# A change to a kernel

A Trainium2 kernel in raw Bass. Each change is traced through the code before it is run; then its result is given, and at the end why.

## The inputs

From the reference program:

~~~python
D_MODEL = 1024
BATCH = 1
SEQ = 256
DEPTH = 1
N_MIXERS = 2
N_ATTN_LAYERS = (DEPTH + N_MIXERS - 1) // N_MIXERS
N_FOURIER_LAYERS = DEPTH // N_MIXERS
N_DIFF_HEADS = 8
DIFF_HEAD_DIM = D_MODEL // N_DIFF_HEADS // 2
DIFF_V_DIM = 2 * DIFF_HEAD_DIM
Q_BLOCK = 128
N_FOURIER_GROUPS = 4
FOURIER_GROUP_DIM = D_MODEL // N_FOURIER_GROUPS
N_EXPERT_GROUPS = 4
EXPERTS_PER_GROUP = 4
N_EXPERTS = N_EXPERT_GROUPS * EXPERTS_PER_GROUP
EXPERT_TOP_K = 2
D_EXPERT = D_MODEL // 2
N_ADA = 6
ADA_INIT_SCALE = 0.5
EPS = 1e-6
N_ATTN_HEADS = 8
ATTN_HEAD_DIM = 64
KV_LATENT = 256
N_IDX_HEADS = 8
IDX_HEAD_DIM = 32
TOPK_MAX = 256
N_RWKV_HEADS = 8
RWKV_HEAD_DIM = 64
DECAY_LORA = 64
AAA_LORA = 64
GATE_LORA = 160
N_GROUPS = 4
EXPERTS_PER_GROUP_2 = 8
N_EXPERTS_2 = N_GROUPS * EXPERTS_PER_GROUP_2
D_EXPERT_2 = 512
TOP_K_EXPERTS = 2
NORM_EPS = 1e-6
GN_EPS = 64e-5
ATTN_W = N_ATTN_HEADS * ATTN_HEAD_DIM
RWKV_W = N_RWKV_HEADS * RWKV_HEAD_DIM
IDX_Q_W = N_IDX_HEADS * IDX_HEAD_DIM
def setup_inputs(seed=0):
    out = dict(first_inputs(seed))
    for name, value in second_inputs(seed + 1).items():
        if name != "x":
            out[name + "_2"] = value
    return out
def setup_inputs(seed=0):
    import zlib
    import numpy as np
    out = dict(_drawn_inputs(seed))
    spreads = {}
    factors = {'norm_mix': 6.666,
     'norm_ffn': 4.158,
     'attn_lam_q1': 3.155,
     'attn_lam_k1': 102.712,
     'attn_lam_q2': 6.639,
     'attn_lam_k2': 8.0,
     'attn_subln': 4.716,
     'router_group_b': 8.0,
     'router_expert_b': 7.964,
     'mix_norm_g_2': 4.313,
     'kv_norm_g_2': 28.621,
     'q_norm_g_2': 30.375,
     'k_norm_g_2': 32.938,
     'rwkv_w2_2': 5.41,
     'rwkv_a0_2': 7.459,
     'rwkv_k_k_2': 200.0,
     'rwkv_k_a_2': 8.0,
     'rwkv_ln_w_2': 200.0,
     'rwkv_ln_b_2': 197.439,
     'moe_norm_g_2': 14.388,
     'router_expert_bias_2': 32.474,
     'rwkv_w0_2': 2.686}
    for name, (base, spread) in spreads.items():
        noise = np.random.default_rng([zlib.crc32(name.encode()), seed]).standard_normal(out[name].shape)
        drawn = base * np.exp(spread * noise) if base else spread * noise
        out[name] = __import__('jax').numpy.asarray(drawn.astype(out[name].dtype))
    for name, factor in factors.items():
        out[name] = (out[name] * factor).astype(out[name].dtype)
    return out
~~~

## The kernel

This version passes the check below. Parts that the changes do not touch are left out, as marked.

~~~python
import math
from contextlib import ExitStack
import numpy as np
import concourse.bass as bass
from concourse import mybir
F32 = mybir.dt.float32
I32 = mybir.dt.int32
ALU = mybir.AluOpType
ACT = mybir.ActivationFunctionType
X = mybir.AxisListType.X
P = 128
S = 256
D = 1024
NT = S // P
KC = D // P
EPS = 1e-6
CELL = 4096
# ... lines 18 to 32 left out
def build(nc, inp, out, debug=None, until=99):
    ctx = ExitStack()
    with ctx:
        def sb(name, cols, dt=F32, parts=P):
            return ctx.enter_context(nc.sbuf_tensor(name, [parts, cols], dt))
        sems = {}
        def sem(name):
# ... lines 40 to 46 stand in the diff
                "p2_loaded1", "p2_loaded2", "p2_loaded3", "branch_loaded0", "branch_loaded1", "out_loaded0"}
        def give_back():
            old = sorted(n for n in sems if n not in KEPT)
            nc.clear_and_free_semaphores([sems.pop(n) for n in old])
# ... lines 51 to 58 left out
        v_step = chain(nc.vector, "v_chain")
        p_step = chain(nc.gpsimd, "p_chain")
# ... lines 61 to 63 left out
        tmp = sb("tmp", CELL)
        x_sb = sb("x_sb", NT * D)
        xn_sb = sb("xn_sb", NT * D)
# ... lines 67 to 69 left out
        ones = sb("ones", P)
        before = sb("before", P)
# ... lines 72 to 87 left out
        x3 = x_sb[:, :].rearrange("p (t d) -> p t d", t=NT)
        xn3 = xn_sb[:, :].rearrange("p (t d) -> p t d", t=NT)
        hT = hT_sb[:, :].rearrange("p (c s) -> p c s", c=KC)
        g_b = gate_rows[:, :].rearrange("p (g d) -> p g d", g=2)
# ... lines 92 to 99 left out
        rowsA = tmp[:, 0:P]
        rowsB = tmp[:, P:2 * P]
        rowsC = tmp[0:16, 2 * P:3 * P]
# ... lines 103 to 105 left out
            return colsB[:, stB[name] + i:stB[name] + i + n]
        lam_in = tmp[:, 512:768].rearrange("p (v d) -> p v d", v=4)
        lam = small[:, 0:8]
        AW = 256
# ... lines 110 to 115 stand in the diff
                                                                        CELL + (i - 4) // 2 * 2 * CELL + (i % 2 + 1) * 2048]
            else:
                a = side[:, ada_turn(i) * 2048:(ada_turn(i) + 1) * 2048]
            return a.rearrange("p (c n) -> p c n", c=8)
        def ada_turn(i):
            return i if i < FIRST_ADA else (i - FIRST_ADA) % 3
        def ada_earlier(i):
            return 0 if i < FIRST_ADA else 1 + (i - FIRST_ADA) // 3
        def load_ada(sp, pieces_):
            for i in pieces_:
                if ada_earlier(i):
                    sp.wait_ge(sem(f"ada_used{ada_turn(i)}"), ada_earlier(i))
                sp.dma_start(side_slot(i), w_cols(inp["ada_w"][0], i * AW, (i + 1) * AW)).then_inc(
                    sem(f"ada_loaded{ada_turn(i)}"), 16)
        def ada_ready(eng, i):
            eng.wait_ge(sem(f"ada_loaded{ada_turn(i)}"), 16 * (ada_earlier(i) + 1))
        ada_count = [0]
        def ada_op(v, i, k):
# ... lines 134 to 145 left out
            else:
                ins.then_inc(sem(f"ada_used{ada_turn(i)}"), 1)
# ... lines 148 to 171 left out
        def ada_wait(eng, n):
            last = {}
            for i in range(n):
                last[ada_turn(i)] = ada_earlier(i) + 1
            for slot, uses in last.items():
                eng.wait_ge(sem(f"ada_used{slot}"), uses)
        def ada_product(pe, i, bank):
            ada_ready(pe, i)
            for j in range(2):
                for k in range(KC):
                    last = pe.matmul(ps[bank][:, 2 * i + j:2 * i + j + 1], side_slot(i)[:, k, j * P:(j + 1) * P],
                                     cond[:, k:k + 1], start=(k == 0), stop=(k == KC - 1))
            last.then_inc(sem(f"ada_used{ada_turn(i)}"), 1)
        def ada_columns(pe, vecs, bank, name, chunks=None):
            for n, m in enumerate(vecs):
                for j in range(KC):
                    if chunks is None or n * KC + j in chunks:
                        last = pe.matmul(ps[bank][:, n * KC + j:n * KC + j + 1], acc[:, m * D + j * P:m * D + (j + 1) * P],
                                         ones[:, 0:1], start=True, stop=True)
            last.then_inc(sem(name), 1)
# ... lines 192 to 199 left out
        def rms_scalar(act, n, scr, ready):
            for t in range(NT):
                act.wait_ge(sem(ready[0]), ready[1 + t])
                act.activation(scr[:, t * D:(t + 1) * D], x3[:, t, :], ACT.Square,
                               accum_out=small[:, 8 + t:9 + t]).then_inc(sem("ssq"), 1)
            act.wait_ge(sem("ms_done"), n + 1)
            act.activation(small[:, 12:14], small[:, 10:12], ACT.Sqrt).then_inc(sem("root"), 1)
        def rms_vector(v, n, out3, weight=None, name="xn_ready"):
            v.wait_ge(sem("ssq"), NT * (n + 1))
            v.tensor_scalar(small[:, 10:12], small[:, 8:10], 1.0 / D, EPS, ALU.mult, ALU.add).then_inc(
                sem("ms_done"), 1)
            v.wait_ge(sem("root"), n + 1)
            v_step(v.reciprocal(small[:, 14:16], small[:, 12:14]))
            for t in range(NT):
                if weight is None:
                    ins = v.tensor_scalar(out3[:, t, :], x3[:, t, :], small[:, 14 + t:15 + t], None, ALU.mult)
                else:
                    ins = v.scalar_tensor_tensor(out3[:, t, :], x3[:, t, :], small[:, 14 + t:15 + t], weight,
                                                 ALU.mult, ALU.mult)
            ins.then_inc(sem(name), 1)
        def hT_tensor(pe, n):
            pe.wait_ge(sem("xn_ready"), n + 1)
            for c in range(KC):
                b = ps[4 + c // 2]
                for t in range(NT):
                    o = (c % 2) * S + t * P
                    last = pe.transpose(b[:, o:o + P], xn3[:, t, c * P:(c + 1) * P], ident[:, :])
                if c % 2:
                    last.then_inc(sem("hT_psum"), 1)
# ... lines 229 to 233 left out
        def hT_vector(v, n):
            for c in HT_VECTOR:
                v.wait_ge(sem("hT_psum"), 4 * n + c // 2 + 1)
                dst, src, scale, shift = hT_args(n, c)
                v.tensor_scalar(dst, src, scale, shift, ALU.mult, ALU.add).then_inc(sem("hT_done_v"), 1)
        def hT_scalar(act, n):
            act.wait_ge(sem("modc_ready"), (1, 2, 3, 4)[n])
            for c in HT_SCALAR:
                act.wait_ge(sem("hT_psum"), 4 * n + c // 2 + 1)
                dst, src, scale, shift = hT_args(n, c)
                act.activation(dst, src, ACT.Identity, scale=scale, bias=shift).then_inc(sem("hT_done_a"), 1)
        def hT_wait(eng, n, c=KC - 1):
            eng.wait_ge(sem("hT_done_v"), 4 * n + len([x for x in HT_VECTOR if x <= c]))
# ... lines 247 to 249 left out
        def router_tensor(pe, k, ne):
            pe.wait_ge(sem(f"router{k}"), 64 if k == 0 else 48)
            rw = tmp[:, 2048:2048 + KC * (4 + ne)].rearrange("p (c n) -> p c n", c=KC)
            for c in range(KC):
                hT_wait(pe, 2 * k + 1, c)
                for t in range(NT):
                    last = pe.matmul(ps[t][:, 0:4 + ne], hT[:, c, t * P:(t + 1) * P], rw[:, c, :],
# ... lines 257 to 262 left out
        MOE = [[inp["expert_w_gate"][0], inp["expert_w_up"][0], inp["expert_w_down"][0]],
# ... lines 264 to 266 left out
        def load_expert(sp, k, cells):
            for i in cells:
                sp.dma_start(expert_cell(i), MOE[k][i % 3][i // 3:i // 3 + 1, :, :].rearrange("o (c p) n -> p (o c) n", p=P)).then_inc(
                    sem(f"moe{k}_loaded{i}"), 16)
        with nc.Block() as block:
            @block.sync
            def _(sp):
# ... lines 274 to 277 left out
                sp.dma_start(x3, inp["x"][0].rearrange("(t p) d -> p t d", p=P)).then_inc(sem("x_loaded"), 16)
                load_ada(sp, range(1, 4))
                sp.wait_ge(sem("rows_zero"), 1)
# ... lines 281 to 300 left out
                for i, m in enumerate((2, 5)):
                    sp.dma_start(g_b[:, i, :], inp["ada_b"][0:1, m * D:(m + 1) * D].broadcast_to((P, D))).then_inc(
# ... lines 303 to 305 left out
            def _(pool):
                p_step(pool.memset(ident[:, :], 0.0))
                pool.affine_select(out=ident[:, :], in_=ident[:, :], compare_op=ALU.not_equal, fill=1.0, base=0,
                                   pattern=[[-1, P]], channel_multiplier=1).then_inc(sem("ident"), 1)
                pool.memset(tmp[:, 0:2 * P], 0.0).then_inc(sem("rows_zero"), 1)
                pool.wait_ge(sem("rows_zero"), 1)
                p_step(pool.memset(ones[:, :], 1.0))
                p_step(pool.memset(headones[:, :], 1.0))
                p_step(pool.affine_select(out=before[:, :], in_=ones[:, :], compare_op=ALU.is_gt, fill=0.0, base=0,
                                          pattern=[[1, P]], channel_multiplier=-1))
                p_step(pool.memset(headones[0:64, 64:128], 0.0))
                p_step(pool.memset(headones[64:128, 0:64], 0.0))
                pool.iota(slot_ids[:, :], pattern=[[1, SLOTS]], base=0, channel_multiplier=0,
                          allow_small_or_imprecise_dtypes=True).then_inc(sem("const"), 1)
            @block.tensor
            def _(pe):
                pe.wait_ge(sem("ident"), 1)
                pe.wait_ge(sem("c_loaded"), 32)
# ... lines 324 to 338 stand in the diff
                act.activation(cond[:, :], ps[2][:, 0:16], ACT.Sigmoid).then_inc(sem("sig_c"), 1)
                rms_scalar(act, 0, xn_sb, ("x_loaded", 16, 16))
            @block.vector
            def _(v):
# ... lines 343 to 353 stand in the diff
                v.wait_ge(sem("cols_done"), 2)
        H = 8
        U = H * NT
        qkT = tmp[:, :].rearrange("p (w h s) -> p w h s", w=2, h=H)
        v3 = xn3
# ... lines 359 to 374 left out
        with nc.Block() as block:
            @block.sync
            def _(sp):
                load_ada(sp, range(8, 12))
                load_attn(sp, (1, 3, 5))
                load_ada(sp, range(12, 24))
                sp.wait_ge(sem("v_psum"), H // 2)
                sp.dma_start(cell(4), w_cols(inp["attn_w_out"][0], 0, 512)).then_inc(sem("wo1_loaded0"), 16)
                load_expert(sp, 0, (0, 2))
                sp.wait_ge(sem("v_psum"), H)
                sp.dma_start(cell(5), w_cols(inp["attn_w_out"][0], 512, 1024)).then_inc(sem("wo1_loaded1"), 16)
                load_expert(sp, 0, (1, 3))
                ada_wait(sp, N_ADA_P)
                load_ada2(sp, range(3))
            @block.gpsimd
            def _(pool):
                for t in range(NT):
                    last = pool.iota(dist[t], pattern=[[-1, S]], base=t * P, channel_multiplier=1,
                                     allow_small_or_imprecise_dtypes=True)
                    last.then_inc(sem("dist"), 1)
            @block.tensor
            def _(pe):
# ... lines 397 to 447 left out
                for h in range(H + 1):
# ... lines 449 to 460 left out
                    else:
                        ada_wait(pe, 24)
# ... lines 463 to 473 left out
                    else:
                        ada_rows(pe, 5, 0, "g_psum")
                        ada_columns(pe, (3, 4), 2, "modc_psum")
# ... lines 477 to 479 left out
            def _(act):
# ... lines 481 to 517 left out
                        act.wait_ge(sem("v_psum"), h + 1)
                        act.activation(v3[:, :, h * P:(h + 1) * P], ps[7][:, 0:S].rearrange("p (t d) -> p t d", t=NT),
                                       ACT.Copy).then_inc(sem("v_out"), 1)
                square(U - 2)
# ... lines 522 to 528 stand in the diff
                for i in range(2):
                    v_step(v.tensor_tensor(lam_in[:, 2 * i, :], lam_in[:, 2 * i, :], lam_in[:, 2 * i + 1, :], ALU.mult))
                    ins = v.tensor_reduce(lam[:, i:i + 1], lam_in[:, 2 * i, :], X, ALU.add)
                ins.then_inc(sem("lam_sums"), 1)
# ... lines 533 to 585 left out
                v.wait_ge(sem("gb_loaded"), 32)
                for i in range(2):
                    v.wait_ge(sem("g_psum"), i + 1)
                    for n in range(2):
# ... lines 590 to 596 stand in the diff
            ne = be.shape[1]
            rw = tmp[:, 2048:2048 + KC * (NG + ne)].rearrange("p (c n) -> p c n", c=KC)
            sp.dma_start(rw[:, :, 0:NG], wg.rearrange("(c p) g -> p c g", p=P)).then_inc(sem(f"router{k}"), 16)
            sp.dma_start(rw[:, :, NG:], we.rearrange("(c p) g -> p c g", p=P)).then_inc(sem(f"router{k}"), 16)
            if bg is not None:
                sp.dma_start(tmp[:, 2400:2400 + NG], bg.broadcast_to((P, NG))).then_inc(sem(f"router{k}"), 16)
            sp.dma_start(tmp[:, 2400 + NG:2400 + NG + ne], be.broadcast_to((P, ne))).then_inc(sem(f"router{k}"), 16)
        oT = hT
        def residual(v, g, i, name):
            t, n = g // 2, g % 2
            v.wait_ge(sem(name), g + 1)
            y = tmp[:, g * 512:(g + 1) * 512]
            v_step(v.tensor_tensor(y, ps[g][:, :], g_b[:, i, n * 512:(n + 1) * 512], ALU.mult))
            xs = x3[:, t, n * 512:(n + 1) * 512]
            v.tensor_tensor(xs, xs, y, ALU.add).then_inc(sem(name + "_x"), 1)
        with nc.Block() as block:
            @block.sync
            def _(sp):
                load_router(sp, 0, inp["router_group_w"][0], inp["router_expert_w"][0].rearrange("d g e -> d (g e)"),
                            inp["router_group_b"], inp["router_expert_b"].rearrange("a g e -> a (g e)"))
                load_ada2(sp, range(3, ADA2_AHEAD))
                sp.wait_ge(sem("y1"), 4)
                load_expert(sp, 0, (4, 5))
# ... lines 620 to 640 left out
            def _(act):
                act.wait_ge(sem("o_ms"), 1)
                act.activation(st_a[:, 16:32], st_a[:, 0:16], ACT.Sqrt).then_inc(sem("o_root"), 1)
                rms_scalar(act, 1, xn_sb, ("y1_x", 2, 4))
                hT_scalar(act, 1)
            @block.vector
            def _(v):
# ... lines 648 to 663 left out
                rms_vector(v, 1, xn3)
                hT_vector(v, 1)
        def route(k, ne, has_bg):
            EP = ne // NG
            NR = NG + ne
            W_TAB = ROUNDS * ne + 2
            rw = tmp[:, 2048:2048 + KC * NR].rearrange("p (c n) -> p c n", c=KC)
            bias = tmp[:, 2400:2400 + NR]
# ... lines 672 to 675 left out
            def t2(*dims):
                n = int(np.prod(dims))
                a = tmp[:, at[0]:at[0] + n]
# ... lines 679 to 690 left out
            cnt, thr, rf = t2(ne), t2(4), t2(4)
            def per(a, n):
                return a.unsqueeze(2).broadcast_to((P, NT, n))
            with nc.Block() as block:
                @block.gpsimd
                def _(pool):
                    pool.iota(prio, pattern=[[-1, 8]], base=8, channel_multiplier=0,
                              allow_small_or_imprecise_dtypes=True).then_inc(sem("prio"), 1)
                @block.tensor
                def _(pe):
                    pe.wait_ge(sem("masked"), k + 1)
                    pe.matmul(ps[1][:, 0:ne], before[:, :], mask[:, 0, 0:ne], start=True, stop=True)
                    pe.matmul(ps[1][:, ne:2 * ne], ones[:, :], mask[:, 0, 0:ne], start=True, stop=False)
                    pe.matmul(ps[1][:, ne:2 * ne], before[:, :], mask[:, 1, 0:ne], start=False, stop=True)
                    pe.matmul(ps[1][:, 2 * ne:3 * ne], ones[:, :], mask[:, 0, 0:ne], start=True, stop=False)
                    pe.matmul(ps[1][:, 2 * ne:3 * ne], ones[:, :], mask[:, 1, 0:ne], start=False, stop=True).then_inc(
                        sem("places"), 1)
                @block.scalar
                def _(act):
                    act.wait_ge(sem("g_shifted"), k + 1)
                    act.activation(gs, gs, ACT.Exp).then_inc(sem("g_exp"), 1)
                    act.wait_ge(sem("d12"), k + 1)
                    act.activation(d12, d12, ACT.Exp).then_inc(sem("d12_exp"), 1)
                @block.vector
                def _(v):
# ... lines 716 to 754 left out
                    for dst, src in ((mask, em_), (gate, ew)):
                        ins = v.tensor_tensor(dst[:, :, 0:ne].rearrange("p t (g e) -> p t g e", g=NG),
                                              ohg.unsqueeze(3).broadcast_to((P, NT, NG, EP)),
                                              src.unsqueeze(2).broadcast_to((P, NT, NG, EP)), ALU.mult)
                        if dst is mask:
# ... lines 760 to 763 left out
                    for q in range(1, ROUNDS):
                        v.tensor_copy(mask[:, :, q * ne:(q + 1) * ne], mask[:, :, 0:ne])
                        v.tensor_copy(gate[:, :, q * ne:(q + 1) * ne], gate[:, :, 0:ne])
                    v.wait_ge(sem("places"), k + 1)
                    pp = ps[1][:, 0:NT * ne].rearrange("p (t n) -> p t n", t=NT)
                    for q in range(ROUNDS):
                        v.tensor_scalar(pos[:, :, q * ne:(q + 1) * ne], pp, -float(q * SLOTS), None, ALU.add)
                    v_step(v.tensor_reduce(cnt[:, 0:1], ps[1][:, 2 * ne:3 * ne], X, ALU.max))
                    for q in range(1, ROUNDS):
                        v_step(v.tensor_scalar(thr[:, q:q + 1], cnt[:, 0:1], float(q * SLOTS), None, ALU.is_gt))
# ... lines 774 to 780 stand in the diff
            mask = mask_t[:, 0:NT * W_TAB].rearrange("p (t n) -> p t n", t=NT)
            gate = gate_t[:, 0:NT * W_TAB].rearrange("p (t n) -> p t n", t=NT)
            xg = hT_sb[:, 0:1024].rearrange("p (c n) -> p c n", c=KC)
            outb = hT_sb[:, 1024:2048]
            hid = tmp[:, 0:FE]
            hidT = tmp[:, FE:2 * FE].rearrange("p (f n) -> p f n", f=FC)
            oh = tmp[:, 1024:1280].rearrange("p (t n) -> p t n", t=NT)
            ohw = tmp[:, 1280:1536].rearrange("p (t n) -> p t n", t=NT)
            pT = tmp[:, 1536:1792]
            zero = tmp[:, 1792:1792 + 512]
            y_ps, gate_ps, up_ps, out_ps = ps[0:4], ps[4], ps[5], ps[6:8]
            n = f"{k}"
            SPARE = {0: {0: 1}, 1: {0: 0, 1: 1}}[k]
            def odd(e, j, par):
                return par == 1 and j == 0 and e in SPARE
            def dst(e, j, par):
                if odd(e, j, par):
                    return side[:, SPARE[e] * CELL:(SPARE[e] + 1) * CELL].rearrange("p (c n) -> p c n", c=KC)
                return expert_cell(3 * e + j)
            def loaded(e, j, par):
                return sem(f"moe{n}_odd{e}" if odd(e, j, par) else f"moe{n}_loaded{3 * e + j}")
# ... lines 802 to 815 stand in the diff
                    if not ahead:
# ... lines 817 to 839 stand in the diff
                    def gather(half):
                        for c in range(4 * half, 4 * half + 4):
                            for t in range(NT):
                                last = pe.matmul((gate_ps, up_ps)[half][:, (c % 4) * P:(c % 4 + 1) * P],
                                                 xn3[:, t, c * P:(c + 1) * P], oh[:, t, :],
                                                 start=(t == 0), stop=(t == NT - 1))
                        last.then_inc(sem("gat_psum" + n), 1)
                    def project(j, bank, par):
                        for c in range(KC):
                            for e in range(2):
                                last = pe.matmul(bank[e * SLOTS:(e + 1) * SLOTS, :], xg[:, c, e * SLOTS:(e + 1) * SLOTS],
                                                 dst(e, j, par)[:, c, :], start=(c == 0), stop=(c == KC - 1))
                        return last
                    def down():
                        for h in range(2):
                            for f in range(FC):
                                for e in range(2):
                                    last = pe.matmul(out_ps[h][e * SLOTS:(e + 1) * SLOTS, :],
                                                     hidT[:, f, e * SLOTS:(e + 1) * SLOTS],
                                                     dst(e, 2, 0)[:, f, h * 512:(h + 1) * 512],
                                                     start=(f == 0), stop=(f == FC - 1))
                        last.then_inc(sem("down_used" + n), 1)
                    def scatter(stop):
                        for t in range(NT):
                            for h in range(2):
                                last = pe.matmul(y_ps[2 * t + h][:, :], pT[:, t * P:(t + 1) * P], outb[:, h * 512:(h + 1) * 512],
                                                 start=False, stop=stop, skip_group_check=True)
                            if stop:
                                last.then_inc(sem("y_done" + n), 1)
                    pe.wait_ge(sem("moe_zero" + n), 1)
                    for b in range(4):
                        pe.matmul(y_ps[b][:, :], zero[:, 0:P], zero, start=True, stop=False, skip_group_check=True)
# ... lines 872 to 874 left out
                    with pe.Fori(0, rounds * (NP // 2)) as i:
                        for par in range(2):
# ... lines 877 to 880 left out
                            project(0, gate_ps, par).then_inc(sem("gate_used" + n), 1)
# ... lines 882 to 891 left out
                            project(1, up_ps, par).then_inc(sem("up_used" + n), 1)
# ... lines 893 to 904 left out
                    pe.wait_ge(sem("out0_done" + n), rounds * NP + 1)
                    pe.wait_ge(sem("out1_done" + n), rounds * NP + 1)
                    scatter(True)
                @block.scalar
                def _(act):
# ... lines 910 to 919 left out
                    with act.Fori(0, rounds * NP) as it:
                        act.wait_ge(sem("gate_used" + n), it + 1)
# ... lines 922 to 924 left out
                        act.wait_ge(sem("down_used" + n), it + 1)
# ... lines 926 to 929 left out
                def _(v):
                    rounds = v.value_load(rounds_i[0:1, 0:1], min_val=1, max_val=ROUNDS)
                    def slots_of(col):
                        for e in range(2):
                            for t in range(NT):
                                if isinstance(col, int):
                                    p1, m1, g1 = [a[:, t, col + e:col + e + 1] for a in (pos, mask, gate)]
                                else:
                                    p1, m1, g1 = [a[:, t, bass.ds(col + e, 1)] for a in (pos, mask, gate)]
# ... lines 939 to 943 left out
                    def body(it, side):
# ... lines 945 to 950 left out
                        v.wait_ge(sem("up_used" + n), it + 1)
# ... lines 952 to 955 left out
                        if side is not None:
                            side(v, it)
                        v.wait_ge(sem("down_used" + n), it + 1)
# ... lines 959 to 964 left out
                    if sides is None:
                        with v.Fori(0, rounds * NP) as it:
                            body(it, None)
                    else:
                        with v.Fori(0, NP) as it:
                            body(it, sides)
                        with v.If(rounds > 1):
# ... lines 972 to 988 stand in the diff
                ws = ada2_slot(j)
                before_ = len([i for i in range(ADA2_AHEAD) if i % 5 == j])
                first_col = ADA2_AHEAD * AW + j * AW + (it * n2 * AW if isinstance(it, int) else 0)
                if eng is nc.sync:
                    cols = (slice(first_col, first_col + AW) if isinstance(it, int) else
                            bass.ds(it * (n2 * AW) + first_col, AW))
# ... lines 995 to 997 left out
                else:
                    a = acc[:, bass.ds(it * (n2 * AW) + first_col, AW)]
# ... lines 1000 to 1008 left out
                            eng.wait_ge(sem("ada2_chain"), it * (n2 * (KC - 1)) + j * (KC - 1) + c + 1)
                        else:
                            ins.then_inc(sem(f"ada2_used{j}"), 1)
# ... lines 1012 to 1018 stand in the diff
            debug(nc, sem, locals())
            return
        give_back()
# ... lines 1022 to 1028 left out
        def p2_load(sp, i, dst, src):
            sp.dma_start(dst, src).then_inc(sem(f"p2_loaded{i % MIX_CELLS}"), 16)
# ... lines 1031 to 1064 left out
        q_tok = tmp[:, 0:1024].rearrange("p (t d) -> p t d", t=NT)
        kvl = tmp[:, 1024:1536].rearrange("p (t d) -> p t d", t=NT)
        qiT = tmp[:, 1536:2048].rearrange("p (c s) -> p c s", c=2)
        kiT = tmp[:, 2048:2304]
        wi_w = tmp[:, 3008:3072].rearrange("p (c n) -> p c n", c=KC)
        krep = tmp[:, 3072:4096].rearrange("p (c n) -> p c n", c=KC)
# ... lines 1071 to 1079 left out
        with nc.Block() as block:
# ... lines 1081 to 1104 left out
            def _(pool):
                pool.memset(mixed[:, 14, :], 0.0).then_inc(sem("mixed_zero"), 1)
                pool.wait_ge(sem("mixed_zero"), 1)
                for m in (M_STRICT, M_INCL, M_16, M_OFF, M_16L, chunk_of):
                    p_step(pool.memset(m, 0.0 if m is M_OFF else 1.0))
# ... lines 1110 to 1130 left out
            def _(pe):
                ada_columns(pe, (0, 1), 1, "modc_psum")
                ada_columns(pe, (3, 4), 2, "modc_psum")
# ... lines 1134 to 1166 left out
                pe.wait_ge(sem("pj_kv_out"), 1)
                pe.wait_ge(sem("pj_qi_out"), 1)
                for m in range(SHIFT_NOW):
# ... lines 1170 to 1177 stand in the diff
                    act.activation(q_tok[:, t, :], ps[t][:, :], ACT.Copy).then_inc(sem("pj_q_out"), 1)
                act.wait_ge(sem("pj_kv"), 1)
                act.activation(tmp[:, 1024:1536], ps[2][:, :], ACT.Copy).then_inc(sem("pj_kv_out"), 1)
                act.wait_ge(sem("pj_qi"), 1)
                act.activation(tmp[:, 1536:2048], ps[3][:, :], ACT.Copy).then_inc(sem("pj_qi_out"), 1)
# ... lines 1183 to 1188 left out
                    shifted_own(act, m)
            @block.vector
            def _(v):
# ... lines 1192 to 1200 stand in the diff
                v.tensor_scalar(omm, colsB[:, MU0:MU0 + 15], -1.0, 1.0, ALU.mult, ALU.add).then_inc(sem("omm"), 1)
                v.wait_ge(sem("gb2_loaded"), 32)
                for i in range(2):
                    v.wait_ge(sem("g_psum"), i + 3)
                    for n in range(2):
                        a = g_b[:, i, n * 512:(n + 1) * 512]
# ... lines 1207 to 1235 left out
        with nc.Block() as block:
            @block.sync
            def _(sp):
                sp.wait_ge(sem("pj_shift"), 12)
                load_gates(sp, 1)
                sp.wait_ge(sem("pj_shift"), 15)
                load_gates(sp, 2)
            @block.gpsimd
            def _(pool):
                pool.iota(dst2, pattern=[[P, NT], [-1, S]], base=0, channel_multiplier=1,
                          allow_small_or_imprecise_dtypes=True).then_inc(sem("dst2"), 1)
                for t in range(NT):
                    pool.wait_ge(sem("idx_score"), t + 1)
                    pool.affine_select(out=work[:, t, :], in_=work[:, t, :], compare_op=ALU.is_ge, fill=-BIG, base=t * P,
                                       pattern=[[-1, S]], channel_multiplier=1).then_inc(sem("idx_causal"), 1)
                pool.wait_ge(sem("drop_raw"), 1)
                for t in range(NT):
                    pool.affine_select(out=drop[:, t, :], in_=drop[:, t, :], compare_op=ALU.is_ge, fill=-1.0, base=t * P,
                                       pattern=[[-1, S]], channel_multiplier=1).then_inc(sem("drop"), 1)
# ... lines 1255 to 1352 left out
            def _(act):
# ... lines 1354 to 1358 left out
                act.activation(acc[:, 4096:5120], tmp[:, 0:1024], ACT.Square).then_inc(sem("q_sq"), 1)
# ... lines 1360 to 1395 left out
            def _(v):
# ... lines 1397 to 1410 left out
                head_norm(acc[:, 4096:5120], 16, "q_sq", "q_ms", "q_root", tmp[:, 0:1024], "q_normed")
# ... lines 1412 to 1493 left out
        tl = tmp[:, :].rearrange("p (w c s) -> p w c s", w=4, c=4)
        rT_, aT_, kT_, bT_ = [tmp[:, i * 1024:(i + 1) * 1024] for i in range(4)]
# ... lines 1496 to 1503 left out
        with nc.Block() as block:
            @block.gpsimd
            def _(pool):
                p_step(pool.memset(t1, 1.0))
                pool.memset(t1.rearrange("p (n c) -> p n c", c=C)[:, :, 0:1], 0.0).then_inc(sem("scan_mask"), 1)
# ... lines 1509 to 1650 left out
        SS = xn_sb[:, :].rearrange("p (q c d) -> p q c d", q=4, c=NC)
# ... lines 1652 to 1658 left out
        with nc.Block() as block:
# ... lines 1660 to 1666 left out
            def _(sp):
                load_gates(sp, 3)
                for i, name in enumerate(("w_branch_attn_2", "w_branch_rwkv_2")):
                    sp.wait_ge(sem("side_gate"), 2 + 8 * (i + 1))
                    sp.dma_start(branch_w[i], inp[name][0].rearrange("(c p) n -> p c n", p=P)).then_inc(
                        sem(f"branch_loaded{i}"), 16)
# ... lines 1673 to 1676 left out
            def _(pool):
                cm = chunk_of.unsqueeze(2).broadcast_to((P, 4, 64))
                for u in range(16):
                    h, t, js, q, b = inst(u)
                    if u >= 2:
                        pool.wait_ge(sem("i_maps"), u - 1)
                    for i, src in enumerate((b_tk, v_tk)):
                        p_step(pool.tensor_tensor(exp_v[b][:, i * S:(i + 1) * S].rearrange("p (c d) -> p c d", c=4),
                                                  src[:, t, h * 64:(h + 1) * 64].unsqueeze(1).broadcast_to((P, 4, 64)), cm, ALU.mult))
                    pool.memset(small[:, 60:61], 0.0).then_inc(sem("i_spread"), 1)
                    pool.wait_ge(sem("i_spread"), u + 1)
            @block.tensor
            def _(pe):
# ... lines 1690 to 1767 left out
                for pair in range(8):
                    for k, (fa, fb) in enumerate(zip(steps(2 * pair), steps(2 * pair + 1))):
                        fa()
                        fb()
                        if k in GATE_AFTER:
                            gate_product(3 * pair + GATE_AFTER.index(k))
            @block.scalar
            def _(act):
                def steps(u):
                    h, t, js, q, b = inst(u)
                    B = 4 * b
                    def sq(n, dst):
                        def f():
                            act.wait_ge(sem(f"i_sq{b}"), 3 * (u // 2) + n)
                            k = 2 if n < 3 else 1
                            act.activation(mat(b, dst, k), ps[B][:, 0:k * P], ACT.Copy).then_inc(sem(f"i_q{b}"), 1)
# ... lines 1784 to 1801 left out
                for pair in range(8):
                    for k, (fa, fb) in enumerate(zip(steps(2 * pair), steps(2 * pair + 1))):
                        if k in (0, 5):
                            gate_sigmoid(3 * pair + k // 5)
                        fa()
                        fb()
                    gate_sigmoid(3 * pair + 2)
            @block.vector
            def _(v):
                v_step(v.memset(SS[:, :, 0, :], 0.0))
                def steps(u):
# ... lines 1813 to 1824 left out
                    def grown(n, src, dst):
                        def f():
                            v.wait_ge(sem(f"i_gr{b}"), 4 * (u // 2) + n)
                            v.tensor_tensor(mat(b, dst), ps[B + 1][:, 0:P], mat(b, src), ALU.add).then_inc(sem(f"i_pt{b}"), 1)
# ... lines 1829 to 1848 left out
                for pair in range(8):
                    for fa, fb in zip(steps(2 * pair), steps(2 * pair + 1)):
# ... lines 1851 to 1860 left out
        with nc.Block() as block:
            @block.sync
            def _(sp):
                sp.dma_start(out_w[0], w_cols(inp["w_out_2"][0], 0, 512)).then_inc(sem("out_loaded0"), 16)
# ... lines 1865 to 1919 left out
            def _(act):
                act.wait_ge(sem("y_centred"), 1)
                act.activation(sq7, acc[:, 2048:3072], ACT.Square).then_inc(sem("y_sq"), 1)
                act.wait_ge(sem("y_var"), 1)
                act.activation(st7, st7, ACT.Sqrt).then_inc(sem("y_root"), 1)
# ... lines 1925 to 1980 left out
        with nc.Block() as block:
            @block.sync
            def _(sp):
                sp.dma_start(out_w[1], w_cols(inp["w_out_2"][0], 512, 1024)).then_inc(sem("out_loaded1"), 16)
                load_router(sp, 1, inp["router_group_w_2"][0], inp["router_expert_w_2"][0], None, inp["router_expert_bias_2"])
                load_expert(sp, 1, (5,))
                sp.wait_ge(sem("branch_out"), 8)
                load_expert(sp, 1, (0, 3, 1))
                sp.wait_ge(sem("y3"), 4)
                load_expert(sp, 1, (4, 2))
# ... lines 1991 to 2012 left out
            def _(act):
                load_sqrt(act, 2)
                rms_scalar(act, 4, xn_sb, ("y3_x", 2, 4))
                hT_scalar(act, 3)
            @block.vector
            def _(v):
                for m in range(8):
                    v.wait_ge(sem("branch"), m + 1)
                    y, h_, g_ = [a.rearrange("p (t n) -> p t n", t=NT) for a in
                                 (ps[4 + m % 4][:, 0:S], mrg_half[:, m, :], mrg[:, m, :])]
                    v_step(v.tensor_tensor(h_, y, gates_sb[:, 2 + m // 4, m % 4, :, :], ALU.mult))
                    v.tensor_tensor(g_, h_, gates_sb[:, m // 4, m % 4, :, :], ALU.add).then_inc(sem("branch_out"), 1)
                for g in range(4):
                    residual(v, g, 0, "y3")
                rms_vector(v, 4, xn3)
                hT_vector(v, 3)
        if debug and until <= 8:
# ... lines 2030 to 2041 stand in the diff
def kernel(**inputs):
    import concourse.bacc as bacc
    from concourse.bass_utils import run_bass_kernel_spmd
    nc = bacc.Bacc("TRN2", target_bir_lowering=False, num_devices=1)
    arrays, inp = {}, {}
    for name, value in inputs.items():
# ... lines 2048 to 2051 left out
        inp[name] = nc.dram_tensor("in_" + name, a.shape, mybir.dt.from_np(a.dtype), kind="ExternalInput").ap()
# ... lines 2053 to 2056 left out
~~~

## The check

Each version is built for the chip and then run in the instruction-level simulator with its race detector on. The run must end, and the outputs must be finite and agree with the reference within bounds. A version can fail by a data race, a semaphore race, a deadlock, NaN or inf, wrong values, a read of memory that it has not written, or a refusal by the build. The simulator fills memory that was never written with NaN and refuses most reads of bytes that still belong to an earlier tile.

## Change 1, to the kernel above

~~~diff
--- before.py
+++ after.py
@@ -40,7 +40,7 @@
             if name not in sems:
                 sems[name] = nc.alloc_semaphore(name)
             return sems[name]
-        KEPT = {"v_chain", "p_chain", "ssq", "ms_done", "root", "x_ready", "xn_ready", "hT_psum", "hT_done_v",
+        KEPT = {"v_chain", "p_chain", "ssq", "ms_done", "root", "x_ready", "x_new0", "xn_ready", "hT_psum", "hT_done_v",
                 "hT_done_a", "modc_ready",
                 "modc_psum", "g_psum", "g_out", "prio", "logits", "masked", "places", "g_shifted", "g_exp", "d12",
                 "d12_exp", "nf_loaded", "ada2_used0", "ada2_used1", "ada2_used2", "pj_shift", "kv_up_loaded", "mixed_own", "mixed_done", "p2_loaded0",
@@ -110,6 +110,7 @@
         N_ADA_P = 6 * D // AW
         FIRST_ADA = 8
         ADA_TENSOR = (2, 5)
+        FIRST_COLS = FIRST_ADA - len(ADA_TENSOR)
         def side_slot(i):
             if i < FIRST_ADA:
                 a = side[:, i * 2048:(i + 1) * 2048] if i < 4 else ring[:, CELL + (i - 4) // 2 * 2 * CELL + i % 2 * 2048:
@@ -324,15 +325,17 @@
                 pe.transpose(ps[2][:, 0:16], rowsC, ident[0:16, 0:16]).then_inc(sem("c_psum"), 1)
                 hT_tensor(pe, 0)
                 pe.wait_ge(sem("cond"), 1)
-                for i in ADA_TENSOR:
-                    ada_product(pe, i, 1)
-                    if i == ADA_TENSOR[0]:
+                for i in range(FIRST_ADA):
+                    if i in ADA_TENSOR:
+                        ada_product(pe, i, 1)
+                    else:
+                        pe.wait_ge(sem(f"ada_used{ada_turn(i)}"), 1)
+                        ada_columns(pe, (0, 1), 1, "modc_psum", (2 * i, 2 * i + 1))
+                    if i == 4:
                         pe.wait_ge(sem("const"), 1)
                         pe.wait_ge(sem("rows_loaded"), 16 * N_ROW_DMAS)
                         pe.transpose(ps[0][:, 0:P], rowsA, ident[:, :])
                         pe.transpose(ps[0][:, P:2 * P], rowsB, ident[:, :]).then_inc(sem("cols_psum"), 1)
-                ada_wait(pe, 8)
-                ada_columns(pe, (0, 1), 1, "modc_psum", [c for c in range(2 * KC) if c // 2 not in ADA_TENSOR])
             @block.scalar
             def _(act):
                 act.wait_ge(sem("c_psum"), 1)
@@ -343,11 +346,12 @@
                 v.wait_ge(sem("sig_c"), 1)
                 v.tensor_tensor(cond[:, :], cond[:, :], ps[2][:, 0:16], ALU.mult).then_inc(sem("cond"), 1)
                 v.wait_ge(sem("cond"), 1)
-                rms_vector(v, 0, xn3)
                 for i in range(FIRST_ADA):
                     for k in range(KC):
                         if i not in ADA_TENSOR:
                             ada_op(v, i, k)
+                    if i == 0:
+                        rms_vector(v, 0, xn3)
                 v.wait_ge(sem("cols_psum"), 1)
                 v.tensor_copy(colsA[:, :], ps[0][:, 0:P]).then_inc(sem("cols_done"), 1)
                 v.tensor_copy(colsB[:, :], ps[0][:, P:2 * P]).then_inc(sem("cols_done"), 1)
@@ -522,7 +526,7 @@
                 square(U - 1)
             @block.vector
             def _(v):
-                v.wait_ge(sem("modc_psum"), 1)
+                v.wait_ge(sem("modc_psum"), FIRST_COLS)
                 fill_modc(v, 1, 0, KC, ps[1], 0, KC, colA("norm_mix", 0, KC), colA("ada_b", 0, KC), colA("ada_b", KC, KC))
                 hT_vector(v, 0)
                 v.wait_ge(sem("lam_loaded"), 64)
@@ -590,7 +594,7 @@
                         a = g_b[:, i, n * 512:(n + 1) * 512]
                         ins = v.tensor_tensor(a, ps[(6, 0)[i] + n][:, :], a, ALU.add)
                     ins.then_inc(sem("g_out"), 1)
-                v.wait_ge(sem("modc_psum"), 2)
+                v.wait_ge(sem("modc_psum"), FIRST_COLS + 1)
                 fill_modc(v, 2, 2 * KC, 3 * KC, ps[2], 0, KC, colA("norm_ffn", 0, KC), colA("ada_b", 3 * KC, KC), colA("ada_b", 4 * KC, KC))
         NG = 4
         def load_router(sp, k, wg, we, bg, be):
@@ -774,7 +778,7 @@
                     v_step(v.tensor_tensor(rf[:, 0:1], thr[:, 1:2], thr[:, 2:3], ALU.add))
                     v_step(v.tensor_tensor(rf[:, 0:1], rf[:, 0:1], thr[:, 3:4], ALU.add))
                     v_step(v.tensor_scalar(rounds_i[:, :], rf[:, 0:1], 1.0, None, ALU.add))
-        def experts(k, ne, sides=None, more_loads=None, ahead=True):
+        def experts(k, ne, sides=None, afterwards=None, ahead=True):
             NP = ne // 2
             W_TAB = ROUNDS * ne + 2
             pos = pos_t[:, 0:NT * W_TAB].rearrange("p (t n) -> p t n", t=NT)
@@ -802,14 +806,20 @@
             def wait_loaded(pe, e, j, i, par):
                 own = j == 0 and e in SPARE
                 pe.wait_ge(loaded(e, j, par), 16 * i + 16 if own else 32 * i + 16 * par + 16)
-            def load_pair(sp, pair, it, par):
+            def load_weights(sp, e, j, pair, par):
+                w = MOE[k][j][bass.ds(2 * pair + e, 1), :, :].rearrange("o (c p) n -> p (o c) n", p=P)
+                sp.dma_start(dst(e, j, par), w).then_inc(loaded(e, j, par), 16)
+            def load_spared(sp, pair, it, par):
+                if not isinstance(it, int):
+                    sp.wait_ge(sem("gate_used" + n), it - 1)
+                for e in SPARE:
+                    load_weights(sp, e, 0, pair, par)
+            def load_rest(sp, pair, it, par):
                 for j in range(3):
                     for e in range(2):
-                        own = j == 0 and e in SPARE
-                        if not (own and isinstance(it, int)):
-                            sp.wait_ge(sem(("gate_used", "up_used", "down_used")[j] + n), it - 1 if own else it)
-                        w = MOE[k][j][bass.ds(2 * pair + e, 1), :, :].rearrange("o (c p) n -> p (o c) n", p=P)
-                        sp.dma_start(dst(e, j, par), w).then_inc(loaded(e, j, par), 16)
+                        if j or e not in SPARE:
+                            sp.wait_ge(sem(("gate_used", "up_used", "down_used")[j] + n), it)
+                            load_weights(sp, e, j, pair, par)
             with nc.Block() as block:
                 @block.sync
                 def _(sp):
@@ -817,23 +827,27 @@
                         load_expert(sp, k, (0, 3, 1, 4, 2, 5))
                     if sides is not None:
                         sides(sp, 0)
-                    load_pair(sp, 1, 1, 1)
+                    load_spared(sp, 1, 1, 1)
+                    with sp.Fori(1, NP // 2) as i:
+                        for par in (1, 0):
+                            it = 2 * i - par
+                            load_spared(sp, it + 1, it + 1, 1 - par)
+                            load_rest(sp, it, it, par)
+                            if sides is not None:
+                                sides(sp, it)
+                    load_rest(sp, NP - 1, NP - 1, 1)
                     if sides is not None:
-                        sides(sp, 1)
-                    with sp.Fori(1, NP // 2) as i:
-                        for par in range(2):
-                            load_pair(sp, 2 * i + par, 2 * i + par, par)
-                            if sides is not None:
-                                sides(sp, 2 * i + par)
+                        sides(sp, NP - 1)
                     rounds = sp.value_load(rounds_i[0:1, 0:1], min_val=1, max_val=ROUNDS)
                     with sp.If(rounds > 1):
                         with sp.Fori(1, rounds) as q:
                             with sp.Fori(0, NP // 2) as i:
                                 for par in range(2):
-                                    load_pair(sp, 2 * i + par, q * NP + 2 * i + par, par)
+                                    load_spared(sp, 2 * i + par, q * NP + 2 * i + par, par)
+                                    load_rest(sp, 2 * i + par, q * NP + 2 * i + par, par)
                     sp.nop()
-                    if more_loads is not None:
-                        more_loads(sp)
+                    if afterwards is not None:
+                        afterwards(sp)
                 @block.tensor
                 def _(pe):
                     rounds = pe.value_load(rounds_i[0:1, 0:1], min_val=1, max_val=ROUNDS)
@@ -972,17 +986,19 @@
                             with v.Fori(NP, rounds * NP) as it:
                                 body(it, None)
                         v.nop()
-                    for g in range(4):
-                        t, h = g // 2, g % 2
-                        v.wait_ge(sem("y_done" + n), t + 1)
-                        y = tmp[:, 2304 + (g % 2) * 512:2304 + (g % 2 + 1) * 512]
-                        v_step(v.tensor_tensor(y, y_ps[g][:, :], g_b[:, 1, h * 512:(h + 1) * 512], ALU.mult))
-                        xs = x3[:, t, h * 512:(h + 1) * 512]
-                        ins = v.tensor_tensor(xs, xs, y, ALU.add)
-                        if g < 3:
-                            v_step(ins)
-                        else:
-                            ins.then_inc(sem("x_ready"), 1)
+                    def y_of(g):
+                        return tmp[:, 2304 + g * 512:2304 + (g + 1) * 512] if g < 3 else tmp[:, 0:512]
+                    for g in range(5):
+                        if g < 4:
+                            t, h = g // 2, g % 2
+                            v.wait_ge(sem("y_done" + n), t + 1)
+                            v.tensor_tensor(y_of(g), y_ps[g][:, :], g_b[:, 1, h * 512:(h + 1) * 512], ALU.mult).then_inc(
+                                sem("gy" + n), 1)
+                        if g:
+                            t, h = (g - 1) // 2, (g - 1) % 2
+                            v.wait_ge(sem("gy" + n), g)
+                            xs = x3[:, t, h * 512:(h + 1) * 512]
+                            v.tensor_tensor(xs, xs, y_of(g - 1), ALU.add).then_inc(sem("x_new" + n), 1)
         def ada2_side(eng, it):
             n2 = ADA2_PER_PAIR
             for j in range(n2):
@@ -1012,7 +1028,7 @@
         route(0, 16, True)
         if until > 4:
             experts(0, 16, sides=ada2_side,
-                    more_loads=lambda sp: sp.dma_start(
+                    afterwards=lambda sp: sp.dma_start(
                         g_b[:, 0, :], inp["norm_final"].rearrange("(a n) -> a n", a=1).broadcast_to((P, D))).then_inc(
                             sem("nf_loaded"), 16))
         if debug and until <= 5:
@@ -1170,8 +1186,8 @@
                     shifted_product(pe, m)
             @block.scalar
             def _(act):
-                rms_scalar(act, 2, xn_sb, ("x_ready", 1, 1))
-                rms_scalar(act, 3, xn_sb, ("x_ready", 2, 2))
+                rms_scalar(act, 2, xn_sb, ("x_new0", 2, 4))
+                rms_scalar(act, 3, xn_sb, ("x_ready", 1, 1))
                 hT_scalar(act, 2)
                 for t in range(NT):
                     act.wait_ge(sem("pj_q"), t + 1)
@@ -1192,9 +1208,9 @@
                 v.wait_ge(sem("nf_loaded"), 16)
                 rms_vector(v, 2, x3, weight=g_b[:, 0, :], name="x_ready")
                 rms_vector(v, 3, xn3)
-                v.wait_ge(sem("modc_psum"), 3)
+                v.wait_ge(sem("modc_psum"), FIRST_COLS + 2)
                 fill_modc(v, 3, 0, KC, ps[1], 0, KC, colA("mix_norm_g_2", 0, KC), colB("ada_b_2", 0, KC), colB("ada_b_2", KC, KC))
-                v.wait_ge(sem("modc_psum"), 4)
+                v.wait_ge(sem("modc_psum"), FIRST_COLS + 3)
                 fill_modc(v, 4, 2 * KC, 3 * KC, ps[2], 0, KC, colA("moe_norm_g_2", 0, KC), colB("ada_b_2", 3 * KC, KC),
                           colB("ada_b_2", 4 * KC, KC))
                 hT_vector(v, 2)
@@ -2030,12 +2046,12 @@
             debug(nc, sem, locals())
             return
         route(1, 32, False)
-        experts(1, 32)
-        with nc.Block() as block:
-            @block.sync
-            def _(sp):
-                sp.dma_start(out[0].rearrange("(t p) d -> p t d", p=P), x3).then_inc(sem("stored"), 16)
-                sp.wait_ge(sem("stored"), 16)
+        def store(sp):
+            for t in range(NT):
+                sp.wait_ge(sem("x_new1"), 2 * t + 2)
+                sp.dma_start(out[0, t * P:(t + 1) * P, :], x3[:, t, :]).then_inc(sem("stored"), 16)
+            sp.wait_ge(sem("stored"), 16 * NT)
+        experts(1, 32, afterwards=store)
         if debug:
             debug(nc, sem, locals())
 OUT_SHAPE = (1, S, D)
~~~

### Trace

1. The hunks in order.
- KEPT gains "x_new0".
- FIRST_COLS = 8 - 2 = 6.
- First block, PE: `ada_columns` moves from one call after `ada_wait(pe, 8)` to six per-piece calls into ps[1]. The `const` wait and the row transposes (ps[0]) move to after i == 4.
- First block, vector: `rms_vector` now follows piece 0.
- The `modc_psum` waits become 6, 7, 8, 9.
- `experts`: `more_loads` is renamed, and `load_pair` is split into `load_spared` and `load_rest`, with spares one pair ahead.
- Vector tail: four y slices in tmp, with new semaphores gy{k} and x_new{k}.
- Phase two: scalar waits x_new0 at 2 and 4, then x_ready at 1.
- The output store moves into `experts(1)` as `afterwards`, in two halves.

2. Columns per piece. `chunks` is (2i, 2i+1), tested against n*KC + j.
- i=0 gives columns 0 and 1, reading acc 0..255. This is piece 0 exactly, as AW = 256.
- i=3 gives chunks 6 and 7, acc 768..1023.
- i=7 gives 14 and 15, where n=1, j=6 and 7, acc 1792..2047.
- i=2 and i=5 are skipped, and their products write columns 4, 5 and 10, 11.
All 16 columns are filled once. In ps[1] each accumulation group is finished before the next one starts, so a later `start=True` clearing bits harms nothing.

3. Is acc ready for each call? `pe.wait_ge(sem(f"ada_used{ada_turn(i)}"), 1)` precedes it, and `ada_turn(i)` is i for i < 8. The last `ada_op` of a piece does `ins.then_inc(sem(f"ada_used..."), 1)`. That covers acc, provided the omitted part of `ada_op` chains its steps.

4. The other operand of `ada_columns` is `ones[:, 0:1]`. Who writes it, and what orders it? In the first block, Pool writes it with `p_step(pool.memset(ones[:, :], 1.0))`. That comes after `ident` and `rows_zero` have been incremented. The first published increment after it is the iota's `.then_inc(sem("const"), 1)`. `p_step` increments p_chain, which no printed non-Pool instruction awaits.

5. PE's waits before the i=0 call are `ident` >= 1, `c_loaded` >= 32, those in `hT_tensor` (xn_ready >= 1), `cond` >= 1 and `ada_used0` >= 1.
- `ident` is incremented before the ones memset, so it carries nothing about it.
- `cond` comes from vector after `sig_c`. `sig_c` comes from scalar after `c_psum`, which is PE's own.
- xn_ready comes from `rms_vector`, which depends on scalar's squares and `x_loaded`.
- `ada_used0` comes from vector after the ada load.
- The visible sync wait is `rows_zero`, incremented before the memset.
None of these passes through `const`. Lines 134 to 145 (inside `ada_op`) and 281 to 300 are left out. The work they name, a product of weights and cond and then loads, has no printed use for ones.

6. Was `const` the earlier guard? Yes. In the old order it stood after product 2 and before the sole `ada_columns`. The new text reaches `pe.wait_ge(sem("const"), 1)` only at the end of i == 4. By then the calls for i = 0, 1, 3 and 4 have read ones. Those reads and Pool's write of ones are unordered. The architecture page of the Trainium skill says engines run in parallel and synchronise only through semaphores. In time the memset would probably finish long before the weights arrive, so the values would be right, but no edge says so.

7. Deadlock in the first block? PE's `hT_tensor` needs xn_ready. Vector reaches `rms_vector` after the eight `ada_op` of piece 0, which need cond and the load. Scalar issues the sigmoid and then the squares. cond needs only `c_psum`, which PE issued before `hT_tensor`. There is no cycle. The row transposes still precede vector's `cols_psum` wait.

8. `modc_psum` counts: six increments in block one, one in the attention block (7), two in phase two (8, 9). The waits are 6, 7, 8 and 9, and the semaphore is kept over `give_back`.

9. Expert loads. `load_spared(1,1,1)` fills the side cells with no wait, as before.
- Loop i=1, par=1: it=1. Spares for it 2 wait gate_used >= 1, which frees the parity-0 cell used by it 0. Then `load_rest(1)` waits for >= 1 on all three.
- par=0: it=2. Spares for 3 wait gate_used >= 2, so the side cell of it 1 is free.
- Last trip with NP=8, i=3: it=5 and 6, with spares 6 and 7. Then `load_rest(7)`.
- With NP=16 the trips end at it 14, and then 15.
Each pair is loaded once. `sides` runs at 0, then 1..6, then 7. From it=1 on, vector's side for `it` needs the loads of `sides(sp, it)`, which sync issues after `load_rest(it)`; `load_rest(it)` waits down_used >= it, reached by PE without side `it`. No cycle appears. Later rounds keep the old thresholds.

10. Tail slices. y 0..2 occupy tmp 2304..3839, and y 3 occupies 0..511, where hid lived. The g=3 write waits y_done >= 2, after PE's last scatter, so every read of hid by PE is over. Tenants of 3328..3839 during `experts` are not printed. gy reaches g before each add, and x_new reaches 4. The adds touch separate x3 slices. PE is finished with the banks of t when y_done reaches t+1.

11. Phase two: x_new0 at 2 and 4 guards the two row tiles. `rms_vector(2, ..., name="x_ready")` is now the first increment of x_ready, matching 1. x_new0 is in KEPT. For the store, x_new1 at 2 and 4 covers each half of x3, and `stored` reaches 32 as awaited.

12. Weighing: the fault in steps 4 to 6 holds on every schedule as a missing edge and is met in the first block. The rest closes, save for the unseen tenant of tmp. The forecast is that the race detector reports PE's read of `ones` against Pool's memset.

Verdict before the run: it fails with a data race (chance of passing: 12 in 100).

### Result

The version failed with a data race.

~~~text
RaceCondition: Single-core race (core 0)
READ(ones) without proper synchronization with prior op WRITE(ones) which is Pool instruction #9, but this READ is only synchronized with Pool instructions through #7.
Prior Instruction I-103 :  PL Memset wait:S[rows_zero]>=1 out=[dt.float32@ones_set:[[128, 128], [1, 128]]] mode=Const constant=1065353216  update:S[p_chain]++1
Current Instruction I-138 :  PE Matmult wait:S[ada_used0]>=1 out=[dt.float32@ps1_set:[[512, 128], [1, 1]]] in=[dt.float32@ones_set:[[128, 128], [1, 1]], dt.float32@acc_set:[[6144, 128], [1, 128]]] start_tensor_calc=True stop_tensor_calc=True tile_size=(128, 128) tile_position=(0, 0) 
~~~

## Trying a fix

Steps 4 to 6 found it: I-103 is Pool's memset of `ones`, instruction #9; I-138, behind `ada_used0` >= 1, reads it knowing Pool only through #7. The existing `const` wait must precede the loop, covering all six `ada_columns` calls.

~~~diff
--- before.py
+++ after.py
@@ -326,4 +326,5 @@
                 hT_tensor(pe, 0)
                 pe.wait_ge(sem("cond"), 1)
+                pe.wait_ge(sem("const"), 1)
                 for i in range(FIRST_ADA):
                     if i in ADA_TENSOR:
@@ -333,5 +334,4 @@
                         ada_columns(pe, (0, 1), 1, "modc_psum", (2 * i, 2 * i + 1))
                     if i == 4:
-                        pe.wait_ge(sem("const"), 1)
                         pe.wait_ge(sem("rows_loaded"), 16 * N_ROW_DMAS)
                         pe.transpose(ps[0][:, 0:P], rowsA, ident[:, :])
~~~

The iota that increments `const` follows the chained memset of `ones`, so every column product and the later row transposes now stand behind it. Pool needs nothing from PE in this block, so the moved wait closes no cycle, and no count changes. What remains is what the first fault may have hidden: the tenant of tmp 3328..3839, the integer call `sides(sp, NP - 1)`, and the early spare loads. Those counts close as printed, so a pass is likely. Chance of passing: 82 in 100.

The patched version passed the check.

The pass shows that, with the `const` wait before the loop, the check reports no unordered read of `ones` and no fault hidden behind it on the paths that this run executed. It proves no other hunk alone, and the patched version was not run on a chip. The patch cures the fault and keeps the change whole. It orders more than these reads need: PE waits for Pool's `before`, `headones` and iota too. An increment on the memset of `ones`, awaited there, would order less.

## Why change 1 failed

The deciding rule is in the architecture page of the Trainium skill: engines synchronise only through semaphores. Before the change, the sole `ada_columns` call of this block followed the loop that held the `const` wait, so the wait protected it. A chip has the same missing order and could read stale `ones`. How often that would happen was not run.

The trace in hindsight. The forecast was right, and by the true cause; steps 4 to 6 hold. Recounted, one detail is too broad: step 9 says that `load_rest(1)` waits on all three semaphores, but for k = 1 both experts are in `SPARE`, so `load_rest` skips j = 0 and waits only on `up_used` and `down_used`. It loads no gate cell there, so nothing is lost. Step 6's "would probably finish long before the weights arrive" is a guess that no run tests.

Steps 3 and 5 leaned on left-out lines. The message settles step 5 for `ones`. The patched version keeps the new load order, the y slices and the store, so the doubt of step 10 about 3328..3839 of tmp produced no failure in the simulator. The trace named no second fault, and the run showed none.

To carry over. When a single late call is split into pieces issued inside an earlier loop, list every operand of the call, constants included. For each one, find the wait that ordered its write before the old call, and check that this wait, or another that orders the same write, precedes the first new call that reads it.
